# A change to a kernel

A Trainium2 kernel in raw Bass. Each change is traced through the code before it is run; then its result is given, and at the end why.

## The inputs

From the reference program:

~~~python
D_MODEL = 1024
BATCH = 1
SEQ = 256
DEPTH = 2
CHUNK = 64
RMS_EPS = 1e-6
CONV_WIDTH = D_MODEL // 2
SHORT_CONV_K = 3
SB_HEADS = 8
SB_HEAD_DIM = 64
SB_WIDTH = SB_HEADS * SB_HEAD_DIM
Q_BLOCK = 128
EVEN_PROJ = 3 * CONV_WIDTH + 3 * SB_WIDTH
EVEN_MIX = CONV_WIDTH + SB_WIDTH
D_INNER = 2 * D_MODEL
SSM_HEAD_DIM = 64
SSM_HEADS = D_INNER // SSM_HEAD_DIM
SSM_GROUPS = 8
SSM_HPG = SSM_HEADS // SSM_GROUPS
SSM_STATE = 128
SSM_CONV_K = 4
SSM_CONV_DIM = D_INNER + 2 * SSM_GROUPS * SSM_STATE
ODD_PROJ = D_INNER + SSM_CONV_DIM + SSM_HEADS
N_EXPERT_GROUPS = 4
EXPERTS_PER_GROUP = 8
N_EXPERTS = N_EXPERT_GROUPS * EXPERTS_PER_GROUP
TOP_K_EXPERT = 2
EXPERT_FF = 512
MOE_BLOCK = 256
kernel_name = 'hybrid_conv_stickbreak_ssd_hmoe'
~~~

The reference program's inputs, by name, type and shape:

~~~text
x: float32 [1, 256, 1024]
even_w_in: float32 [1, 1024, 3072]
even_conv_w: float32 [1, 3, 512]
even_w_out: float32 [1, 1024, 1024]
odd_in_proj: float32 [1, 1024, 6176]
odd_conv_w: float32 [1, 4, 4096]
odd_conv_b: float32 [1, 4096]
odd_dt_bias: float32 [1, 32]
odd_a_log: float32 [1, 32]
odd_d_skip: float32 [1, 32]
odd_norm_w: float32 [1, 2048]
odd_out_proj: float32 [1, 2048, 1024]
norm_mix: float32 [2, 1024]
norm_ffn: float32 [2, 1024]
router_g_w: float32 [2, 1024, 4]
router_g_b: float32 [2, 4]
router_e_w: float32 [2, 4, 1024, 8]
router_e_b: float32 [2, 4, 8]
expert_w_gate: float32 [2, 32, 1024, 512]
expert_w_up: float32 [2, 32, 1024, 512]
expert_w_down: float32 [2, 32, 512, 1024]
final_norm: float32 [1024]
~~~

## The kernel

This version passes the check below. Parts that the changes do not touch are left out, as marked.

~~~python
from contextlib import ExitStack, contextmanager
import concourse.bass as bass
from concourse import mybir
F32 = mybir.dt.float32
BF16 = mybir.dt.bfloat16
I32 = mybir.dt.int32
ALU = mybir.AluOpType
ACT = mybir.ActivationFunctionType
AX = mybir.AxisListType.X
P = 128
D = 1024
KC = D // P
TT = 2
SEQ = TT * P
EVEN_UNITS = 4
ODD_UNITS = 8
HPG = 4
HD = 64
HEADS = 32
XB0, BB0, CB0 = 2048, 4096, 5120
DT0 = 6144
NE = 32
NG = 4
EPG = 8
# ... lines 25 to 30 stand in the diff
ds = bass.ds
class Chain:
    def __init__(self, eng, sem, base=0):
        self.eng, self.sem, self.base, self.n = eng, sem, base, 0
    def link(self, ins):
        ins.then_inc(self.sem, 1)
        self.n += 1
        self.eng.wait_ge(self.sem, self.base + self.n)
    @contextmanager
    def loop(self, start, end, per):
        first = self.base + self.n
        with self.eng.Fori(start, end) as i:
            self.base, self.n = (i - start) * per + first, 0
            yield i
# ... lines 45 to 65 stand in the diff
                  odd_dt_bias, odd_a_log, odd_d_skip, odd_norm_w, odd_out_proj, norm_mix, norm_ffn,
                  router_g_w, router_g_b, router_e_w, router_e_b, expert_w_gate, expert_w_up,
                  expert_w_down, final_norm, out):
    with ExitStack() as ctx:
        def sb(name, shape, dt=F32):
            return ctx.enter_context(nc.sbuf_tensor(name, shape, dt))
        def ps(name, shape):
            return ctx.enter_context(nc.psum_tensor(name, shape, F32))
        S = {n: ctx.enter_context(nc.semaphore(n)) for n in SEMS}
        h = sb("h", [P, TT, D])
        hs = sb("hs", [P, TT, KC, P])
# ... lines 77 to 84 stand in the diff
        strict = sb("strict", [P, P])
        ones = sb("ones", [P, P])
        zero_bf = sb("zero_bf", [P, 512], BF16)
        iota = sb("iota", [P, NE])
# ... lines 89 to 94 stand in the diff
        nmix = sb("nmix", [P, 2, KC])
        nffn = sb("nffn", [P, 2, KC])
        conv_raw = sb("conv_raw", [P, P])
# ... lines 98 to 101 left out
        dskip = sb("dskip", [P, 16])
        wr = sb("wr", [P, 2, KC, NG + NE])
        rbias = sb("rbias", [P, 2, NG + NE])
# ... lines 105 to 115 stand in the diff
                for k in shape:
# ... lines 117 to 130 stand in the diff
        hidS, gbS, ch = take(SEQ), take(SEQ), take(SEQ + 2)
# ... lines 132 to 138 stand in the diff
        xT = [take(2, SEQ) for _ in range(2)]
# ... lines 140 to 146 left out
        yz, sq = take(2, SEQ), take(2, SEQ)
# ... lines 148 to 154 stand in the diff
        lg = take(TT, NG + NE)
# ... lines 156 to 158 left out
        cnt = take(2 * NE + 8)
# ... lines 160 to 163 left out
        xs = take(KC, QUAD * CAP)
        eg, hb, hT = take(P), take(P), take(P)
        yq = take(QUAD, 256)
        o_sel = take(P, rows=NE)
# ... lines 168 to 174 stand in the diff
        pa, pb, wa, wb = (ps(n, [P, 512]) for n in ("pa", "pb", "wa", "wb"))
        BANKS = [pa, pb, wa, wb]
        pa2, pb2 = (b[:, :].rearrange("p (a b) -> p a b", a=2) for b in (pa, pb))
# ... lines 178 to 181 left out
        GU = [wa[:, 256 * s:256 * s + 256].rearrange("p (g n) -> p g n", g=2) for s in range(2)]
# ... lines 183 to 187 left out
        h_d = x[0].rearrange("(t p) d -> p t d", p=P)
        out_d = out[0].rearrange("(t p) d -> p t d", p=P)
        block = ctx.enter_context(nc.Block())
        @block.sync
        def _(sp_):
            def chunk_even(u, c):
                blocks = (slice(1, 3), slice(0, 4, 3), slice(4, 6))[c]
                if u:
                    sp_.wait_ge((S["gc_hid"], S["gb_q"], S["k_v"])[c], u)
                sp_.dma_start(w_c[c][:, :, :, :], w_in_e[:, :, blocks, P * u:P * u + P]
                              ).then_inc((S["c0_in"], S["c1_in"], S["c2_in"])[c], 16)
            def rows_even(u):
                if u:
# ... lines 201 to 237 stand in the diff
            for c in range(3):
                chunk_even(1, c)
            for u in range(2, EVEN_UNITS):
                for c in range(3):
                    expert_part(0, u - 2, u - 2, c)
# ... lines 243 to 256 stand in the diff
            with sp_.Fori(1, ODD_UNITS - 1) as g:
# ... lines 258 to 273 stand in the diff
            nc.gpsimd.iota(iota[:, :], pattern=[[1, NE]], base=0, channel_multiplier=0,
# ... lines 275 to 288 left out
            chain.link(nc.gpsimd.affine_select(out=group_of[:, :], in_=group_of[:, :], compare_op=ALU.is_ge,
                                               fill=0.0, base=0, pattern=[[-HPG, ODD_UNITS]],
                                               channel_multiplier=1))
# ... lines 292 to 297 stand in the diff
            def af(*a, **k):
                return nc.scalar.activation(*a, **k)
            act.dma_start(nmix[:, :, :], norm_mix.rearrange("l (p k) -> p l k", k=KC)).then_inc(S["par_vec"], 16)
            act.dma_start(conv_raw[:, :], odd_conv_w[0].rearrange("k (t c) -> (k t) c", c=P)).then_inc(S["par_conv"], 16)
            act.dma_start(vec_raw[0:32, :], odd_conv_b[0].rearrange("(t c) -> t c", c=P)).then_inc(S["par_conv"], 16)
            act.dma_start(vec_raw[32:48, :], odd_norm_w[0].rearrange("(t c) -> t c", c=P)).then_inc(S["par_conv"], 16)
            act.dma_start(vec_raw[48:60, :], even_conv_w[0].rearrange("k (t c) -> (k t) c", c=P)).then_inc(S["par_conv"], 16)
            def late_params():
                act.dma_start(nffn[:, :, :], norm_ffn.rearrange("l (p k) -> p l k", k=KC)).then_inc(S["par_wr"], 16)
                for l in range(2):
                    act.dma_start(wr[:, l, :, 0:NG],
                                  router_g_w[l].rearrange("(p k) g -> p k g", k=KC)).then_inc(S["par_wr"], 16)
                    for g in range(NG):
                        act.dma_start(wr[:, l, :, NG + EPG * g:NG + EPG * g + EPG],
                                      router_e_w[l, g].rearrange("(p k) e -> p k e", k=KC)).then_inc(S["par_wr"], 16)
                    act.dma_start(rbias[:, l, 0:NG], router_g_b[l].partition_broadcast(P)).then_inc(S["par_wr"], 16)
                    act.dma_start(rbias[:, l, NG:], router_e_b[l].rearrange("g e -> (g e)").partition_broadcast(P)
                                  ).then_inc(S["par_wr"], 16)
                act.dma_start(dtb[:, :], odd_dt_bias[0].partition_broadcast(P)).then_inc(S["par_head"], 16)
                act.dma_start(alog[:, :], odd_a_log[0].partition_broadcast(P)).then_inc(S["par_head"], 16)
# ... lines 318 to 338 stand in the diff
                    act.wait_ge(S["hs_t"], 4 * n + b + 1)
                    for j in range(2):
                        k = 2 * b + j
                        af(hnT[:, k, :], BANKS[b][:, 256 * j:256 * j + 256], ACT.Identity,
                           scale=wcol[:, k:k + 1]).then_inc(S["hnt_act"], 1)
# ... lines 344 to 390 left out
            def expert_block(q, l, E, j):
                s = j % 2
                act.wait_ge(S["gu_done"], E + 1)
                af(eg, GU[s][:, 0, :], ACT.Exp, scale=-1.0).then_inc(S["gexp"], 1)
                act.wait_ge(S["ht_done"], E + 1)
# ... lines 396 to 402 stand in the diff
                ins.then_inc(S["y_copied"], 1)
            def overflow(k, s):
                act.wait_ge(S["ov_gu"], k + 1)
                af(o_eg, GU[s][:, 0, :], ACT.Exp, scale=-1.0).then_inc(S["ov_exp"], 1)
                act.wait_ge(S["ov_ht"], k + 1)
                af(o_hT, HT_ps, ACT.Copy).then_inc(S["ov_htc"], 1)
                act.wait_ge(S["ov_dn"], k + 1)
                af(o_y, Y_ps, ACT.Copy).then_inc(S["ov_yc"], 1)
# ... lines 411 to 495 left out
        def _(dve):
            chain = Chain(dve, S["dve_chain"])
            v = nc.vector
            link = chain.link
            def newton(r, x, tmp):
                link(v.tensor_tensor(tmp, r, r, ALU.mult))
                link(v.tensor_tensor(tmp, tmp, x, ALU.mult))
# ... lines 503 to 513 stand in the diff
                                st[:, 4, 0:1], None, ALU.mult).then_inc(S["hs_dve"], 1)
                for b in (0, 1):
                    dve.wait_ge(S["hs_t"], 4 * n + b + 1)
                    v.tensor_tensor(hnT[:, 2 * b:2 * b + 2, :], BANKS[b][:, :].rearrange("p (a b) -> p a b", a=2),
# ... lines 518 to 531 stand in the diff
            for m in range(2 * QUAD - 1):
# ... lines 533 to 539 stand in the diff
            dve.wait_ge(S["conv_cols"], 2)
            def even_ch(u):
                dve.wait_ge(S["hid_copied"], u + 1)
                v.tensor_tensor(ch[:, 2:], pa[:, 0:SEQ], hidS, ALU.mult).then_inc(S["ch_done"], 1)
# ... lines 544 to 591 left out
            def one_hot_first(dst, src, m, n, tmp):
# ... lines 593 to 598 left out
                link(v.tensor_tensor(dst, tmp, col(m8[:, 7, :]), ALU.is_equal))
            def bc(a, n):
# ... lines 601 to 607 stand in the diff
                link(v.tensor_tensor(dd[:, :, 0:NG], lg[:, :, 0:NG], bc(gmax, NG), ALU.subtract))
                link(v.tensor_scalar(rt2[:, :, 0:NG], rt2[:, :, 0:NG], BIG, -BIG, ALU.mult, ALU.add))
# ... lines 610 to 626 left out
                link(v.tensor_tensor(oh2, oh2, bc(g2, NE), ALU.mult))
# ... lines 628 to 639 stand in the diff
                base = (NE + 1) * l
# ... lines 641 to 643 left out
                v.tensor_tensor_scan(table[:, base + 1:base + NE + 1], ones[0:1, 0:NE], ov,
                                     cnt[0:1, 2 * NE:2 * NE + 1], ALU.mult, ALU.add).then_inc(S["table_done"], 1)
# ... lines 646 to 649 left out
            def select_quad(q):
                v.tensor_tensor(quad_slots.rearrange("p t (e s) -> p t e s", e=QUAD),
                                iota[:, :].unsqueeze(1).unsqueeze(1).to_broadcast([P, TT, QUAD, CAP]),
                                pos[:, :, ds(q * QUAD, QUAD)].unsqueeze(3).to_broadcast([P, TT, QUAD, CAP]),
                                ALU.is_equal).then_inc(S["quad_sel"], 1)
            def gathered(q, l, half):
                dve.wait_ge(S["gath_done"], q * 2 + (2 * (NE // QUAD + 1) * l + half + 1))
                k = slice(KC // 2 * half, KC // 2 * half + KC // 2)
                v.tensor_tensor(xs[:, k, :], XG, nffn[:, l, k].unsqueeze(2).to_broadcast([P, KC // 2, QUAD * CAP]),
                                ALU.mult).then_inc(S["xs_done"], 1)
# ... lines 660 to 666 stand in the diff
                oc = Chain(dve, S["ovf_chain"], k * 8)
                dve.wait_ge(S["ov_done"], k + 1)
                oc.link(v.tensor_scalar(o_sel, ident[0:NE, ds(e, 1)].to_broadcast([NE, P]), 1.0, None, ALU.mult))
                v.tensor_tensor(o_S, o_iota.unsqueeze(1).to_broadcast([P, TT, CAP]),
                                pos[:, :, ds(e, 1)].to_broadcast([P, TT, CAP]), ALU.is_equal).then_inc(S["ov_sel"], 1)
                dve.wait_ge(S["ov_b"], k + 1)
                oc.link(v.tensor_scalar(o_G4, B_ps[:, 0:SEQ], o_slot, None, ALU.is_equal))
                oc.link(v.tensor_tensor(o_G4, o_G4, B_ps[:, SEQ:], ALU.mult))
                v.tensor_tensor(o_xs, o_XG, nffn[:, l, :].unsqueeze(2).to_broadcast([P, KC, CAP]), ALU.mult
                                ).then_inc(S["ov_x"], 1)
                oc.link(v.tensor_scalar(o_iota, o_iota, float(CAP), None, ALU.add))
                oc.link(v.tensor_scalar(o_slot, o_slot, float(CAP), None, ALU.add))
                dve.wait_ge(S["ov_exp"], k + 1)
                oc.link(v.tensor_scalar(o_eg, o_eg, 1.0, None, ALU.add))
                oc.link(v.reciprocal(o_eg, o_eg))
                oc.link(v.tensor_tensor(o_eg, o_eg, GU[s][:, 0, :], ALU.mult))
                v.tensor_tensor(o_h, o_eg, GU[s][:, 1, :], ALU.mult).then_inc(S["ov_h"], 1)
                assert oc.n == 8
            def moe(l):
                if l == 0:
# ... lines 687 to 694 stand in the diff
                    for j in range(QUAD):
                        s = j % 2
                        e = q * QUAD + j
                        E = e + NE * l
# ... lines 699 to 705 left out
                        v.tensor_tensor(hb, eg, GU[s][:, 1, :], ALU.mult).then_inc(S["h_done"], 1)
# ... lines 707 to 713 left out
                            gathered(q + 1, l, 1)
# ... lines 715 to 727 stand in the diff
                dve.wait_ge(S["z1_exp"], g + 1)
# ... lines 729 to 749 left out
            def group_selector(g):
                v.tensor_scalar(gsel, group_of[:, ds(g, 1)].to_broadcast([HEADS, P]), 1.0, None, ALU.mult).then_inc(S["gsel_done"], 1)
            dve.wait_ge(S["par_head"], 4 * 16)
# ... lines 753 to 759 stand in the diff
            dve.wait_ge(S["alog_exp"], 1)
            link(v.tensor_tensor(dta, dtv, w0.unsqueeze(1).to_broadcast([P, TT, HEADS]), ALU.mult))
            v.tensor_scalar(dta, dta, -1.0, None, ALU.mult).then_inc(S["dt_a"], 1)
            dve.wait_ge(S["cum_done"], 1)
# ... lines 764 to 837 left out
            moe(1)
# ... lines 839 to 849 stand in the diff
            def zero_acc():
                for b in range(4):
                    ins = mm(acc[:, b, :], zero_bf[:, 0:P], zero_bf[:, :], start=True, stop=True,
# ... lines 853 to 859 stand in the diff
                        for t in range(TT):
# ... lines 861 to 868 stand in the diff
                return ins
            def out_project(m, u):
                pe.wait_ge(S["wo_in"], (u + 1) * 16)
                for t in range(TT):
                    for n in range(2):
# ... lines 874 to 880 stand in the diff
            nc.tensor.transpose(pa[:, P:P + 60], vec_raw[:, :], ident[0:60, 0:60]).then_inc(S["conv_raw_t"], 1)
# ... lines 882 to 887 stand in the diff
                    pe.wait_ge(S["kv_copied"], 2 * u)
                project(pa[:, 0:SEQ], w_c[0], 0)
                project(pa[:, SEQ:], w_c[0], 1).then_inc(S["gc_hid"], 1)
# ... lines 891 to 951 left out
            def route(l):
# ... lines 953 to 971 stand in the diff
                    ins = nc.tensor.transpose(wa[0:NE, SEQ + P * t:SEQ + P * t + P], gates[:, t, :], ident[:, :])
                ins.then_inc(S["pos_t"], 1)
            def rows_of(e, l, j):
                pe.wait_ge(S["prep_sel"], e + (NE * l + 1))
# ... lines 976 to 978 left out
            def gather_quad(q, l, half):
                pe.wait_ge(S["quad_sel"], q + ((NE // QUAD + 1) * l + 1))
                if l or half or not isinstance(q, int):
                    pe.wait_ge(S["xs_done"], q * 2 + (2 * (NE // QUAD + 1) * l + half))
                for k in range(KC // 2):
                    for t in range(TT):
# ... lines 985 to 997 stand in the diff
                        ins = mm(Y_ps[32 * c:32 * c + 32, :], ht[:, 32 * j:32 * j + 32],
                                 w_dn[s][:, j, 256 * b:256 * b + 256], start=(j == 0), stop=(j == 3))
                return ins
            def combine_quad():
                for b in range(4):
# ... lines 1003 to 1009 stand in the diff
                        r = slice(32 * c, 32 * c + 32)
# ... lines 1011 to 1017 stand in the diff
                for c in range(KC):
                    for t in range(TT):
# ... lines 1020 to 1048 stand in the diff
                        if l or j:
# ... lines 1050 to 1089 stand in the diff
                    pe.wait_ge(S["x1_silu"], g)
# ... lines 1091 to 1093 left out
                project(pb[:, SEQ:], w_c[1], 1).then_inc(S["x1_done"], 1)
# ... lines 1095 to 1133 left out
            def odd_out(g, p):
# ... lines 1135 to 1141 stand in the diff
            pe.wait_ge(S["csx_done"], 1)
# ... lines 1143 to 1166 left out
def kernel(**inputs):
# ... lines 1168 to 1173 left out
    for name in _INS:
        a = _np.ascontiguousarray(inputs[name])
        arrays[f"in_{name}"] = a
        args.append(nc.dram_tensor(f"in_{name}", a.shape, _mybir.dt.from_np(a.dtype), kind="ExternalInput").ap())
    args.append(nc.dram_tensor("out_0", (1, SEQ, D), _mybir.dt.from_np(_np.dtype("float32")),
# ... lines 1179 to 1182 left out
~~~

## The check

Each version is built for the chip and then run in the instruction-level simulator with its race detector on. The run must end, and the outputs must be finite and agree with the reference within bounds. A version can fail by a data race, a semaphore race, a deadlock, NaN or inf, wrong values, a read of memory that it has not written, or a refusal by the build. The simulator fills memory that was never written with NaN and refuses most reads of bytes that still belong to an earlier tile.

## Change 1, to the kernel above

~~~diff
--- before.py
+++ after.py
@@ -25,6 +25,8 @@
 FF = 512
 QUAD = 4
 CAP = 32
+SLOT = (0, 1, 2, 1)
+NORMS = 5
 MAXB = SEQ // CAP
 EPS = 1e-6
 BIG = 1.0e30
@@ -45,21 +47,20 @@
             assert self.n == per, (self.n, per)
         self.base, self.n = first + (end - start) * per, 0
 SEMS = """
-x_in par_vec par_conv par_head par_row par_wr fnorm_in out_stored
+x_in0 x_in1 par_vec par_conv par_head par_row par_wr fnorm_in out_stored
 consts_pool consts_dve
 c0_in c1_in c2_in wo_in
-gu_in0 gu_in1 dn_in0 dn_in1
+gu_in0 gu_in1 gu_in2 dn_in0 dn_in1 dn_in2
 dve_chain act_chain pool_chain ovf_chain
 conv_raw_t conv_cols
-sum_sq mean_sq rstd_guess hs_dve hs_act hs_t hnt_dve hnt_act h_next zeroed
-mix_acc
+sum_sq mean_sq rstd hs_dve hs_act hs_t hnt_dve hnt_act h_part oproj_t0 y_ready
 gc_hid hid_copied ch_done gb_q gb_copied q_copied k_v kv_copied conv_done
 z_done z_copied z_log sp_done r_done att_in att_exp att_done av_done av_copied oproj
 dt_raw dt_pre dt_exp dt_ln dt_a cum_done cum_used csx_done alog_exp
 z1_done z1_exp z1_silu x1_done x1_tap x1_conv x1_exp x1_silu bc_done bc_tap bc_conv bc_exp bc_silu
 gsel_done csrow_done seg_done decay_done cb_done decay_used xst_done xdt_done y_done yz_done yss_done yms_done yguess mix1_done
 logits route_d route_e mask_done ranks table_done pos_t pg_done
-prep_sel quad_sel b_done g4_done gath_done xs_done gu_done gexp h_done ht_done ht_copied dn_done y_copied comb_done
+prep_sel quad_sel b_done g4_done gath_done xs_done gu_done gexp h_done ht_done ht_copied dn_done y_copied comb_part
 ov_sel ov_b ov_x ov_gu ov_exp ov_h ov_ht ov_htc ov_dn ov_yc ov_done
 """.split()
 def trunk_program(nc, x, even_w_in, even_conv_w, even_w_out, odd_in_proj, odd_conv_w, odd_conv_b,
@@ -77,8 +78,10 @@
         hnT = sb("hnT", [P, KC, SEQ])
         w_gu = [sb(f"w_gu{s}", [P, 2, KC, FF]) for s in range(2)]
         w_dn = [sb(f"w_dn{s}", [P, FF // P, D]) for s in range(2)]
-        w_c = [sb(f"w_c{j}", [P, KC, 2, P]) for j in range(3)]
-        w_o = sb("w_o", [P, 2, D])
+        w_x = sb("w_x", [P, 4, 2 * D])
+        w_c = [w_x[:, j, :].rearrange("p (k a b) -> p k a b", k=KC, a=2) for j in range(3)]
+        w_o = w_x[:, 3, :].rearrange("p (j n) -> p j n", j=2)
+        w_gu.append(w_x[:, :, :].rearrange("p (g a) (k f) -> p g (a k) f", g=2, k=KC // 2))
         ident = sb("ident", [P, P])
         upper = sb("upper", [P, P])
         lower = sb("lower", [P, P])
@@ -89,6 +92,7 @@
         slot_id = sb("slot_id", [P, 1])
         descend = sb("descend", [P, NE])
         one_c = sb("one_c", [P, 1])
+        minus_half = sb("minus_half", [P, TT])
         group_of = sb("group_of", [HEADS, ODD_UNITS])
         rank_of = sb("rank_of", [HEADS, HPG])
         turned = sb("turned", [NE, NE // QUAD, 2 * QUAD - 1])
@@ -105,11 +109,13 @@
         dtb = sb("dtb", [P, HEADS])
         alog = sb("alog", [P, HEADS])
         wdt = sb("wdt", [P, KC, HEADS])
-        st = sb("st", [P, 8, TT])
+        st = sb("st", [P, 6, TT])
         table = sb("table", [1, 2 * (NE + 1)], I32)
         ARENA = 11520
         arena = sb("arena", [P, ARENA])
-        def carve():
+        XDN = ARENA - FF // P * D
+        w_dn.append(arena[:, XDN:].rearrange("p (j n) -> p j n", n=D))
+        def carve(limit):
             at = [0]
             def take(*shape, rows=P):
                 n = 1
@@ -117,14 +123,14 @@
                     n *= k
                 v = arena[0:rows, at[0]:at[0] + n]
                 at[0] += n
-                assert at[0] <= ARENA, at[0]
+                assert at[0] <= limit, at[0]
                 if len(shape) == 2:
                     v = v.rearrange("p (a b) -> p a b", a=shape[0])
                 if len(shape) == 3:
                     v = v.rearrange("p (a b c) -> p a b c", a=shape[0], b=shape[1])
                 return v
             return take
-        take = carve()
+        take = carve(XDN)
         qS = [take(SEQ) for _ in range(2)]
         kS = [take(SEQ) for _ in range(2)]
         vS = [take(TT, P) for _ in range(2)]
@@ -132,7 +138,7 @@
         cacc = take(SEQ)
         zS, lS, sp, att = take(2, 384), take(2, 384), take(2, 384), take(2, 384)
         mix = [take(2, SEQ) for _ in range(2)]
-        take = carve()
+        take = carve(ARENA)
         mix1 = [take(2, SEQ) for _ in range(2)]
         ez = take(2, SEQ)
         sz = [take(2, SEQ) for _ in range(2)]
@@ -148,7 +154,7 @@
         ms, rg, rt = take(SEQ), take(SEQ), take(SEQ)
         dtv, dta, csn = (take(TT, HEADS) for _ in range(3))
         w0, dtw = take(HEADS), take(HEADS)
-        take = carve()
+        take = carve(XDN)
         pos = take(TT, NE + QUAD)
         gates = take(TT, NE)
         mask = take(TT, NE)
@@ -168,7 +174,14 @@
         o_S, o_G4, o_xs = take(TT, CAP), take(SEQ), take(KC, CAP)
         o_eg, o_h, o_hT, o_y = take(P), take(P), take(P), take(256)
         o_iota, o_slot = take(NE), take(1)
-        junk = arena[:, ARENA - D:ARENA]
+        squares = hs[:, :, :, :].rearrange("p t k m -> p t (k m)")
+        def norm_parts(n):
+            if n == 0:
+                return [(t, slice(0, D)) for t in range(TT)]
+            if n % 2:
+                return [(t, slice(512 * c, 512 * c + 512)) for t in range(TT) for c in range(2)]
+            return [(t, slice(256 * c, 256 * c + 256)) for c in range(4) for t in range(TT)]
+        sums = st[:, 0:4, :].rearrange("p a t -> p (a t)").rearrange("p (t a) -> p t a", t=TT)
         fnorm = hnT[:, 0:4, :].rearrange("p a b -> p (a b)")
         y_out = w_c[0][:, :, :, :].rearrange("p k a b -> p (k a b)").rearrange("p (t d) -> p t d", t=TT)
         acc = ps("acc", [P, 4, 512])
@@ -201,37 +214,49 @@
                     sp_.wait_ge(S["oproj"], u)
                 a = w_out_e[P * u:P * u + P]
                 sp_.dma_start(w_o[:, :, :], a).then_inc(S["wo_in"], 16)
-            def chunks_odd(g, first=False):
-                sp_.wait_ge(S["gc_hid"], EVEN_UNITS) if first else sp_.wait_ge(S["z1_done"], g)
+            def chunks_odd(g):
+                if not isinstance(g, int) or g:
+                    sp_.wait_ge(S["z1_done"], g)
                 sp_.dma_start(w_c[0][:, :, :, :].rearrange("p k a b -> p k (a b)"),
                               w_in_o[:, :, ds(g * 256, 256)]).then_inc(S["c0_in"], 16)
-                sp_.wait_ge(S["gb_q"], EVEN_UNITS) if first else sp_.wait_ge(S["x1_done"], g)
+                if not isinstance(g, int) or g:
+                    sp_.wait_ge(S["x1_done"], g)
                 sp_.dma_start(w_c[1][:, :, :, :].rearrange("p k a b -> p k (a b)"),
                               w_in_o[:, :, ds(g * 256 + XB0, 256)]).then_inc(S["c1_in"], 16)
-                sp_.wait_ge(S["k_v"], EVEN_UNITS) if first else sp_.wait_ge(S["bc_done"], g)
+                if not isinstance(g, int) or g:
+                    sp_.wait_ge(S["bc_done"], g)
                 bc = w_in_o[:, :, BB0:DT0].rearrange("p k (a n) -> p k a n", a=2)
                 sp_.dma_start(w_c[2][:, :, :, :], bc[:, :, :, ds(g * P, P)]).then_inc(S["c2_in"], 16)
             def rows_odd(g):
                 sp_.wait_ge(S["oproj"], g + EVEN_UNITS)
                 sp_.dma_start(w_o[:, :, :], w_out_o[:, ds(g * 2, 2), :]).then_inc(S["wo_in"], 16)
-            def slot_free(l, e):
-                sp_.wait_ge(S["dn_done"], e + (NE * l - 1))
-                n = sp_.value_load(table[0:1, ds(e + ((NE + 1) * l - 1), 1)], min_val=0, max_val=2 * NE)
+            def expert_through(l, e):
+                sp_.wait_ge(S["dn_done"], e + (NE * l + 1))
+                n = sp_.value_load(table[0:1, ds(e + ((NE + 1) * l + 1), 1)], min_val=0, max_val=2 * NE)
                 sp_.wait_ge(S["ov_done"], n + 1)
             def expert_part(l, e, s, part):
-                gu, dn = (S["gu_in0"], S["gu_in1"])[s], (S["dn_in0"], S["dn_in1"])[s]
                 w = (expert_w_gate, expert_w_up, expert_w_down)[part][l, ds(e, 1), :, :]
                 if part < 2:
-                    sp_.dma_start(w_gu[s][:, part], w.rearrange("a (p k) f -> p (a k) f", k=KC)).then_inc(gu, 16)
+                    sp_.dma_start(w_gu[s][:, part], w.rearrange("a (p k) f -> p (a k) f", k=KC)
+                                  ).then_inc((S["gu_in0"], S["gu_in1"], S["gu_in2"])[s], 16)
                 else:
-                    sp_.dma_start(w_dn[s][:, :, :], w.rearrange("a (j p) n -> p (a j) n", p=P)).then_inc(dn, 16)
+                    sp_.dma_start(w_dn[s][:, :, :], w.rearrange("a (j p) n -> p (a j) n", p=P)
+                                  ).then_inc((S["dn_in0"], S["dn_in1"], S["dn_in2"])[s], 16)
+            def expert(l, e, j, parts=range(3)):
+                expert_through(l, e - (4, 2, 4, 2)[j])
+                for part in parts:
+                    expert_part(l, e, SLOT[j], part)
             def expert_stream(l):
-                with sp_.Fori(1, NE // 2) as i:
-                    for s in range(2):
-                        slot_free(l, i * 2 + s)
-                        for part in range(3):
-                            expert_part(l, i * 2 + s, s, part)
-            sp_.dma_start(h[:, :, :], h_d).then_inc(S["x_in"], 16)
+                expert(l, QUAD, 0, (0, 1))
+                expert(l, QUAD - 1, QUAD - 1)
+                expert_part(l, QUAD, SLOT[0], 2)
+                for j in range(1, QUAD):
+                    expert(l, QUAD + j, j)
+                with sp_.Fori(2, NE // QUAD) as q:
+                    for j in range(QUAD):
+                        expert(l, q * QUAD + j, j)
+            for t in range(TT):
+                sp_.dma_start(h[:, t, :], h_d[:, t, :]).then_inc((S["x_in0"], S["x_in1"])[t], 16)
             for c in range(3):
                 chunk_even(0, c)
             rows_even(0)
@@ -243,14 +268,20 @@
                     chunk_even(u, c)
                 rows_even(u - 1)
             rows_even(EVEN_UNITS - 1)
-            chunks_odd(0, first=True)
-            rows_odd(0)
+            expert_part(0, 2, 2, 2)
+            sp_.wait_ge(S["gc_hid"], EVEN_UNITS)
+            sp_.wait_ge(S["gb_q"], EVEN_UNITS)
+            expert_part(0, 2, 2, 0)
+            sp_.wait_ge(S["k_v"], EVEN_UNITS)
+            sp_.wait_ge(S["oproj"], EVEN_UNITS)
+            expert_part(0, 2, 2, 1)
             sp_.wait_ge(S["table_done"], 1)
             expert_stream(0)
+            expert_through(0, NE - 2)
+            chunks_odd(0)
+            rows_odd(0)
             for s in range(2):
-                sp_.wait_ge(S["dn_done"], NE - 1 + s)
-                n = sp_.value_load(table[0:1, NE - 1 + s:NE + s], min_val=0, max_val=2 * NE)
-                sp_.wait_ge(S["ov_done"], n + 1)
+                expert_through(0, (NE - QUAD, NE - 1)[s])
                 for part in range(3):
                     expert_part(1, s, s, part)
             chunks_odd(1)
@@ -258,16 +289,25 @@
                 chunks_odd(g + 1)
                 rows_odd(g)
             rows_odd(ODD_UNITS - 1)
+            sp_.wait_ge(S["z1_done"], ODD_UNITS)
+            sp_.wait_ge(S["x1_done"], ODD_UNITS)
+            expert_part(1, 2, 2, 0)
+            sp_.wait_ge(S["bc_done"], ODD_UNITS)
+            sp_.wait_ge(S["oproj"], EVEN_UNITS + ODD_UNITS)
+            expert_part(1, 2, 2, 1)
+            expert_part(1, 2, 2, 2)
             sp_.wait_ge(S["table_done"], 2)
             expert_stream(1)
-            sp_.wait_ge(S["h_next"], 5)
-            sp_.dma_start(out_d, y_out).then_inc(S["out_stored"], 16)
-            sp_.wait_ge(S["out_stored"], 16)
+            for t in range(TT):
+                sp_.wait_ge(S["y_ready"], t + 1)
+                sp_.dma_start(out_d[:, t, :], y_out[:, t, :]).then_inc(S["out_stored"], 16)
+            sp_.wait_ge(S["out_stored"], 16 * TT)
         @block.gpsimd
         def _(pool):
             chain = Chain(pool, S["pool_chain"])
             nc.gpsimd.memset(ones[:, :], 1.0)
             nc.gpsimd.memset(one_c[:, :], 1.0)
+            nc.gpsimd.memset(minus_half[:, :], -0.5)
             nc.gpsimd.memset(ident[:, :], 0.0)
             nc.gpsimd.memset(zero_bf[:, :], 0.0)
             nc.gpsimd.memset(group_of[:, :], 1.0)
@@ -292,6 +332,9 @@
             nc.gpsimd.affine_select(out=group_of[:, :], in_=group_of[:, :], compare_op=ALU.is_ge, fill=0.0,
                                     base=HPG - 1, pattern=[[HPG, ODD_UNITS]],
                                     channel_multiplier=-1).then_inc(S["consts_pool"], 1)
+            for n in range(NORMS):
+                pool.wait_ge(S["mean_sq"], n + 1)
+                nc.gpsimd.tensor_tensor(st[:, 4, :], st[:, 5, :], minus_half[:, :], ALU.pow).then_inc(S["rstd"], 1)
         @block.scalar
         def _(act):
             chain = Chain(act, S["act_chain"])
@@ -318,21 +361,17 @@
                 act.dma_start(wdt[:, :, :], w_in_o[:, :, DT0:DT0 + HEADS]).then_inc(S["par_head"], 16)
                 act.dma_start(skip_row[:, :], odd_d_skip[0].partition_broadcast(P)).then_inc(S["par_head"], 16)
             def norm(n, wcol):
-                if n == 0:
-                    act.wait_ge(S["x_in"], 16)
-                else:
-                    act.wait_ge(S["h_next"], n)
-                for t in range(TT):
-                    ins = af(junk[:, :], h[:, t, :], ACT.Square, accum_out=st[:, 0, t:t + 1])
-                    if t == 0:
-                        chain.link(ins)
+                for i, (t, cols) in enumerate(norm_parts(n)):
+                    if n == 0:
+                        act.wait_ge((S["x_in0"], S["x_in1"])[t], 16)
+                    else:
+                        act.wait_ge(S["h_part"], 4 * n - 3 + (i if n % 2 else i // TT))
+                    c = cols.start // (cols.stop - cols.start)
+                    ins = af(squares[:, t, cols], h[:, t, cols], ACT.Square, accum_out=sums[:, t, c:c + 1])
                 ins.then_inc(S["sum_sq"], 1)
-                act.wait_ge(S["mean_sq"], n + 1)
-                chain.link(af(st[:, 2, :], st[:, 1, :], ACT.Ln))
-                af(st[:, 3, :], st[:, 2, :], ACT.Exp, scale=-0.5).then_inc(S["rstd_guess"], 1)
                 if wcol is None:
                     return
-                act.wait_ge(S["hs_dve"], 2 * n + 1)
+                act.wait_ge(S["rstd"], n + 1)
                 af(hs[:, 1, :, :], h[:, 1, :].rearrange("p (q k) -> p k q", k=KC), ACT.Identity,
                    scale=st[:, 4, 1:2]).then_inc(S["hs_act"], 1)
                 for b in (2, 3):
@@ -396,7 +435,7 @@
                 af(hT, HT_ps, ACT.Copy).then_inc(S["ht_copied"], 1)
                 act.wait_ge(S["dn_done"], E + 1)
                 if j == 0:
-                    act.wait_ge(S["comb_done"], q + (NE // QUAD * l + 1))
+                    act.wait_ge(S["comb_part"], q * 4 + (NE * l + 4))
                 for c in range(4):
                     r = slice(32 * c, 32 * c + 32)
                     ins = af(yq[r, (c + j) % 4, :], Y_ps[r, :], ACT.Copy)
@@ -503,11 +542,10 @@
                 link(v.tensor_scalar(tmp, tmp, -0.5, 1.5, ALU.mult, ALU.add))
             def norm(n, wcol):
                 dve.wait_ge(S["sum_sq"], n + 1)
-                v.tensor_scalar(st[:, 1, :], st[:, 0, :], 1.0 / D, EPS, ALU.mult, ALU.add).then_inc(S["mean_sq"], 1)
-                dve.wait_ge(S["rstd_guess"], n + 1)
-                newton(st[:, 3, :], st[:, 1, :], st[:, 5, :])
-                v.tensor_tensor(st[:, 4, :], st[:, 3, :], st[:, 5, :], ALU.mult).then_inc(S["hs_dve"], 1)
-                dve.wait_ge(S["hs_dve"], 2 * n + 1)
+                parts = 1 if n == 0 else 2 if n % 2 else 4
+                link(v.tensor_reduce(out=st[:, 5, :], in_=sums[:, :, 0:parts], axis=AX, op=ALU.add))
+                v.tensor_scalar(st[:, 5, :], st[:, 5, :], 1.0 / D, EPS, ALU.mult, ALU.add).then_inc(S["mean_sq"], 1)
+                dve.wait_ge(S["rstd"], n + 1)
                 if wcol is None:
                     return
                 v.tensor_scalar(hs[:, 0, :, :], h[:, 0, :].rearrange("p (q k) -> p k q", k=KC),
@@ -518,14 +556,11 @@
                                     wcol[:, 2 * b:2 * b + 2].unsqueeze(2).to_broadcast([P, 2, SEQ]),
                                     ALU.mult).then_inc(S["hnt_dve"], 1)
             def residual_mixer(l):
-                dve.wait_ge(S["oproj"], (EVEN_UNITS, EVEN_UNITS + ODD_UNITS)[l])
                 for t in range(TT):
+                    dve.wait_ge((S["oproj_t0"], S["oproj"])[t], (EVEN_UNITS, EVEN_UNITS + ODD_UNITS)[l])
                     for n in range(2):
-                        ins = v.tensor_tensor(h[:, t, 512 * n:512 * n + 512], h[:, t, 512 * n:512 * n + 512],
-                                              acc[:, 2 * t + n, :], ALU.add)
-                        if t + n < 2:
-                            link(ins)
-                ins.then_inc(S["h_next"], 1)
+                        v.tensor_tensor(h[:, t, 512 * n:512 * n + 512], h[:, t, 512 * n:512 * n + 512],
+                                        acc[:, 2 * t + n, :], ALU.add).then_inc(S["h_part"], 1)
             dve.wait_ge(S["consts_pool"], 1)
             v.tensor_reduce(out=rank_of[:, :], in_=ident[0:HEADS, 0:HEADS].rearrange("p (g r) -> p r g", r=HPG),
                             axis=AX, op=ALU.add).then_inc(S["consts_dve"], 1)
@@ -533,7 +568,7 @@
                 v.tensor_copy(turned[:, :, m:m + 1], ident[0:NE, (QUAD - 1 - m) % QUAD:NE:QUAD].unsqueeze(2))
             v.memset(ch[:, 0:2], 0.0).then_inc(S["consts_dve"], 1)
             v.memset(table[:, 0:1], 0).then_inc(S["ov_done"], 1)
-            v.memset(cnt[:, 0:1], 0.0).then_inc(S["comb_done"], 1)
+            v.memset(cnt[:, 0:1], 0.0).then_inc(S["comb_part"], 4)
             dve.wait_ge(S["conv_raw_t"], 1)
             v.tensor_copy(conv_cols[:, :], pa[:, 0:P]).then_inc(S["conv_cols"], 1)
             v.tensor_copy(vec_cols[:, :], pa[:, P:P + 60]).then_inc(S["conv_cols"], 1)
@@ -601,7 +636,7 @@
                 return a.unsqueeze(2).to_broadcast([P, TT, n])
             def route(l):
                 dve.wait_ge(S["logits"], l + 1)
-                plog = pa[:, 0:P].rearrange("p (t n) -> p t n", t=TT)[:, :, 0:NG + NE]
+                plog = acc[:, 0:TT, 0:NG + NE]
                 link(v.tensor_tensor(lg, plog, rbias[:, l, :].unsqueeze(1).to_broadcast([P, TT, NG + NE]), ALU.add))
                 gmax, m1, m2, gs, s1, g1, g2 = (m8[:, j, :] for j in range(7))
                 one_hot_first(rt2[:, :, 0:NG], lg[:, :, 0:NG], gmax, NG, rt1[:, :, 0:NG])
@@ -628,12 +663,13 @@
                 link(v.tensor_tensor(gates, oh1, oh2, ALU.add))
                 dve.wait_ge(S["ranks"], l + 1)
                 prk = pb[:, 0:2 * NE].rearrange("p (t n) -> p t n", t=TT)
+                cs, ov = cnt[0:1, 0:NE], cnt[0:1, NE:2 * NE]
+                v.tensor_copy(cs, pb[0:1, 2 * NE:3 * NE])
                 link(v.memset(pos[:, :, NE:], -1.0))
                 link(v.tensor_tensor(pos[:, :, 0:NE], prk, mask, ALU.mult))
                 v.tensor_scalar(pos[:, :, 0:NE], pos[:, :, 0:NE], -1.0, None, ALU.add).then_inc(S["mask_done"], 1)
                 dve.wait_ge(S["mask_done"], 2 * l + 2)
-                cs, ov = cnt[0:1, 0:NE], cnt[0:1, NE:2 * NE]
-                link(v.tensor_copy(cs, pb[0:1, 2 * NE:3 * NE]))
+                select_quad(0)
                 link(v.tensor_scalar(ov, cs, float(CAP), None, ALU.is_gt))
                 for b in range(2, MAXB):
                     link(v.scalar_tensor_tensor(ov, cs, float(CAP * b), ov, ALU.is_gt, ALU.add))
@@ -660,7 +696,7 @@
             def slot_gates(q, e, l, b):
                 dve.wait_ge(S["b_done"], e + (NE * l + 1))
                 if b == 0:
-                    dve.wait_ge(S["comb_done"], q + NE // QUAD * l + 1)
+                    dve.wait_ge(S["comb_part"], q * 4 + (NE * l + 4))
                 link(v.tensor_scalar(G4[b], B_ps[:, 0:SEQ], slot_id[:, :], None, ALU.is_equal))
                 v.tensor_tensor(G4[b], G4[b], B_ps[:, SEQ:], ALU.mult).then_inc(S["g4_done"], 1)
             def overflow(e, k, l, s):
@@ -687,8 +723,6 @@
                     dve.wait_ge(S["par_wr"], 15 * 16)
                 norm(2 * l + 1, nffn[:, l, :])
                 route(l)
-                dve.wait_ge(S["pg_done"], l + 1)
-                select_quad(0)
                 gathered(0, l, 0)
                 gathered(0, l, 1)
                 with chain.loop(0, NE // QUAD, QUAD * 6) as q:
@@ -715,13 +749,11 @@
                         with dve.If(k0 < k1):
                             with dve.Fori(k0, k1) as k:
                                 overflow(e, k, l, s)
-                dve.wait_ge(S["comb_done"], NE // QUAD * (l + 1) + 1)
                 for c in range(4):
+                    dve.wait_ge(S["comb_part"], NE * (l + 1) + c + 1)
                     a = h[:, :, 256 * c:256 * c + 256]
-                    ins = v.tensor_tensor(a, a, acc[:, c, :].rearrange("p (t n) -> p t n", t=TT), ALU.add)
-                    if c < 3:
-                        link(ins)
-                ins.then_inc(S["h_next"], 1)
+                    v.tensor_tensor(a, a, acc[:, c, :].rearrange("p (t n) -> p t n", t=TT), ALU.add
+                                    ).then_inc(S["h_part"], 1)
             moe(0)
             norm(2, nmix[:, 1, :])
             def odd_z(g, p):
@@ -753,7 +785,7 @@
             for q in range(2):
                 v.tensor_copy(dskip[64 * q:64 * q + 64, :], skip_row[64 * q:64 * q + 64, q:HEADS:2])
             dve.wait_ge(S["dt_raw"], 1)
-            v.tensor_tensor(dtv, pa[:, 0:TT * HEADS].rearrange("p (t n) -> p t n", t=TT),
+            v.tensor_tensor(dtv, acc[:, 0:TT, 0:HEADS],
                             dtb[:, :].unsqueeze(1).to_broadcast([P, TT, HEADS]), ALU.add).then_inc(S["dt_pre"], 1)
             dve.wait_ge(S["dt_ln"], 1)
             link(v.scalar_tensor_tensor(dtv, dtv, 0.0, dta, ALU.max, ALU.add))
@@ -839,11 +871,8 @@
             norm(4, None)
             dve.wait_ge(S["fnorm_in"], 16)
             for t in range(TT):
-                ins = v.scalar_tensor_tensor(y_out[:, t, :], h[:, t, :], st[:, 4, t:t + 1], fnorm,
-                                             ALU.mult, ALU.mult)
-                if t == 0:
-                    link(ins)
-            ins.then_inc(S["h_next"], 1)
+                v.scalar_tensor_tensor(y_out[:, t, :], h[:, t, :], st[:, 4, t:t + 1], fnorm,
+                                       ALU.mult, ALU.mult).then_inc(S["y_ready"], 1)
         @block.tensor
         def _(pe):
             mm = nc.tensor.matmul
@@ -853,7 +882,7 @@
                              skip_group_check=True)
                 return ins
             def transposes(n):
-                pe.wait_ge(S["hs_dve"], 2 * n + 2)
+                pe.wait_ge(S["hs_dve"], n + 1)
                 pe.wait_ge(S["hs_act"], n + 1)
                 for b in range(4):
                     for j in range(2):
@@ -861,8 +890,16 @@
                             o = BANKS[b][:, 256 * j + P * t:256 * j + P * t + P]
                             ins = nc.tensor.transpose(o, hs[:, t, 2 * b + j, :], ident[:, :])
                     ins.then_inc(S["hs_t"], 1)
-                pe.wait_ge(S["hnt_dve"], 2 * n + 2)
-                pe.wait_ge(S["hnt_act"], 4 * n + 4)
+            def by_tile(n, dst, w):
+                for b in range(4):
+                    if b < 2:
+                        pe.wait_ge(S["hnt_dve"], 2 * n + b + 1)
+                    else:
+                        pe.wait_ge(S["hnt_act"], 4 * n + 2 * b - 2)
+                    for k in (2 * b, 2 * b + 1):
+                        for t in range(TT):
+                            ins = mm(dst[t], hnT[:, k, P * t:P * t + P], w[:, k, :], start=(k == 0), stop=(k == KC - 1))
+                return ins
             def project(dst, w, j, used=None):
                 for k in range(KC):
                     ins = mm(dst, w[:, k, j, :], hnT[:, k, :], start=(k == 0), stop=(k == KC - 1))
@@ -874,7 +911,7 @@
                         for j in range(2):
                             ins = mm(acc[:, 2 * t + n, :], m[:, j, P * t:P * t + P], w_o[:, j, 512 * n:512 * n + 512],
                                      start=False, stop=False, skip_group_check=True)
-                ins.then_inc(S["oproj"], 1)
+                    ins.then_inc((S["oproj_t0"], S["oproj"])[t], 1)
             pe.wait_ge(S["consts_pool"], 1)
             pe.wait_ge(S["par_conv"], 64)
             nc.tensor.transpose(pa[:, 0:P], conv_raw[:, :], ident[:, :])
@@ -882,6 +919,8 @@
             zero_acc()
             pe.wait_ge(S["conv_cols"], 2)
             transposes(0)
+            pe.wait_ge(S["hnt_dve"], 2)
+            pe.wait_ge(S["hnt_act"], 4)
             def even_c0(u):
                 pe.wait_ge(S["c0_in"], 16 * (u + 1))
                 if u:
@@ -953,19 +992,15 @@
                 transposes(2 * l + 1)
                 if l == 0:
                     pe.wait_ge(S["par_wr"], 15 * 16)
-                for t in range(TT):
-                    for k in range(KC):
-                        ins = mm(pa[:, 64 * t:64 * t + NG + NE], hnT[:, k, P * t:P * t + P], wr[:, l, k, :],
-                                 start=(k == 0), stop=(k == KC - 1))
-                ins.then_inc(S["logits"], 1)
-                pe.wait_ge(S["h_next"], 2 * l + 1)
-                zero_acc()
+                pe.wait_ge(S["h_part"], 4 * (2 * l + 1))
+                by_tile(2 * l + 1, [acc[:, t, 0:NG + NE] for t in range(TT)], wr[:, l]).then_inc(S["logits"], 1)
                 pe.wait_ge(S["mask_done"], 2 * l + 1)
                 mm(pb[:, 0:NE], upper[:, :], mask[:, 0, :], start=True, stop=True)
                 mm(pb[:, NE:2 * NE], upper[:, :], mask[:, 1, :], start=True, stop=False)
                 mm(pb[:, NE:2 * NE], ones[:, :], mask[:, 0, :], start=False, stop=True)
                 mm(pb[:, 2 * NE:3 * NE], ones[:, :], mask[:, 0, :], start=True, stop=False)
                 mm(pb[:, 2 * NE:3 * NE], ones[:, :], mask[:, 1, :], start=False, stop=True).then_inc(S["ranks"], 1)
+                zero_acc()
                 pe.wait_ge(S["mask_done"], 2 * l + 2)
                 for t in range(TT):
                     nc.tensor.transpose(wa[0:NE, P * t:P * t + P], pos[:, t, 0:NE], ident[:, :])
@@ -985,13 +1020,15 @@
                         ins = mm(XG[:, k, :], hs[:, t, KC // 2 * half + k, :], quad_slots[:, t, :],
                                  start=(t == 0), stop=(t == TT - 1))
                 ins.then_inc(S["gath_done"], 1)
-            def gate_up(xb, c0, s):
+            def gate_up(xb, c0, J):
+                s = SLOT[J]
                 for k in range(KC):
                     for j in range(4):
-                        ins = mm(GU[s][32 * j:32 * j + 32, :, :], xb[:, k, c0:c0 + CAP], w_gu[s][:, :, k, P * j:P * j + P],
+                        ins = mm(GU[J % 2][32 * j:32 * j + 32, :, :], xb[:, k, c0:c0 + CAP], w_gu[s][:, :, k, P * j:P * j + P],
                                  start=(k == 0), stop=(k == KC - 1))
                 return ins
-            def down(ht, s, turn=0):
+            def down(ht, J, turn=0):
+                s = SLOT[J]
                 for j in range(4):
                     for c in range(4):
                         b = (c + turn) % 4
@@ -1003,7 +1040,7 @@
                     for t in range(TT):
                         ins = mm(acc[:, b, 256 * t:256 * t + 256], G4[b][:, P * t:P * t + P], yq[:, b, :],
                                  start=False, stop=False, skip_group_check=True)
-                return ins
+                    ins.then_inc(S["comb_part"], 1)
             def combine(g4, y):
                 for t in range(TT):
                     for c in range(4):
@@ -1011,7 +1048,7 @@
                         ins = mm(acc[:, c, 256 * t:256 * t + 256], g4[r, P * t:P * t + P], y[r, :],
                                  start=False, stop=False, skip_group_check=True, tile_position=(32 * c, 0))
                 return ins
-            def overflow(k, E, l, s):
+            def overflow(k, E, l, J):
                 pe.wait_ge(S["ov_sel"], k + 1)
                 pe.wait_ge(S["y_copied"], E + 1)
                 mm(B_ps[:, :], o_sel, PG, start=True, stop=True)
@@ -1020,29 +1057,29 @@
                         ins = mm(o_XG[:, c, :], hs[:, t, c, :], o_S[:, t, :], start=(t == 0), stop=(t == TT - 1))
                 ins.then_inc(S["ov_b"], 1)
                 pe.wait_ge(S["ov_x"], k + 1)
-                gate_up(o_xs, 0, s).then_inc(S["ov_gu"], 1)
+                gate_up(o_xs, 0, J).then_inc(S["ov_gu"], 1)
                 pe.wait_ge(S["ov_h"], k + 1)
                 nc.tensor.transpose(HT_ps, o_h, ident[:, :]).then_inc(S["ov_ht"], 1)
                 pe.wait_ge(S["ov_htc"], k + 1)
-                down(o_hT, s).then_inc(S["ov_dn"], 1)
+                down(o_hT, J).then_inc(S["ov_dn"], 1)
                 pe.wait_ge(S["ov_yc"], k + 1)
                 combine(o_G4, o_y).then_inc(S["ov_done"], 1)
             def moe(l):
                 route(l)
+                gather_quad(0, l, 0)
+                gather_quad(0, l, 1)
                 pe.wait_ge(S["pg_done"], l + 1)
                 pe.wait_ge(S["table_done"], l + 1)
-                gather_quad(0, l, 0)
-                gather_quad(0, l, 1)
                 with pe.Fori(0, NE // QUAD) as q:
                     for j in range(QUAD):
-                        s = j % 2
-                        i = q * (QUAD // 2) + j // 2
+                        s = SLOT[j]
+                        n = q * 2 + (2 * (NE // QUAD) * l + j // 2 + 1) if s == 1 else q + (NE // QUAD * l + 1)
                         e = q * QUAD + j
                         E = e + NE * l
-                        pe.wait_ge((S["gu_in0"], S["gu_in1"])[s], i * 32 + (NE // 2 * l + 1) * 32)
+                        pe.wait_ge((S["gu_in0"], S["gu_in1"], S["gu_in2"])[s], n * 32)
                         if j == 0:
                             pe.wait_ge(S["xs_done"], q * 2 + (2 * (NE // QUAD + 1) * l + 2))
-                        gate_up(xs, CAP * j, s).then_inc(S["gu_done"], 1)
+                        gate_up(xs, CAP * j, j).then_inc(S["gu_done"], 1)
                         rows_of(e, l, j)
                         if j == QUAD - 1:
                             gather_quad(q + 1, l, 0)
@@ -1050,40 +1087,38 @@
                             pe.wait_ge(S["y_copied"], E)
                         pe.wait_ge(S["h_done"], E + 1)
                         nc.tensor.transpose(HT_ps, hb, ident[:, :]).then_inc(S["ht_done"], 1)
-                        pe.wait_ge((S["dn_in0"], S["dn_in1"])[s], i * 16 + (NE // 2 * l + 1) * 16)
+                        pe.wait_ge((S["dn_in0"], S["dn_in1"], S["dn_in2"])[s], n * 16)
                         pe.wait_ge(S["ht_copied"], E + 1)
-                        down(hT, s, turn=j).then_inc(S["dn_done"], 1)
+                        down(hT, j, turn=j).then_inc(S["dn_done"], 1)
                         if j == QUAD - 1:
                             gather_quad(q + 1, l, 1)
-                            pe.wait_ge(S["y_copied"], E + 1)
-                            pe.wait_ge(S["g4_done"], E + 1)
-                            combine_quad().then_inc(S["comb_done"], 1)
                         k0 = pe.value_load(table[0:1, ds(e + (NE + 1) * l, 1)], min_val=0, max_val=2 * NE)
                         k1 = pe.value_load(table[0:1, ds(e + ((NE + 1) * l + 1), 1)], min_val=0, max_val=2 * NE)
                         with pe.If(k0 < k1):
                             with pe.Fori(k0, k1) as k:
-                                overflow(k, E, l, s)
+                                overflow(k, E, l, j)
+                        if j == QUAD - 1:
+                            pe.wait_ge(S["y_copied"], E + 1)
+                            pe.wait_ge(S["g4_done"], E + 1)
+                            combine_quad()
             moe(0)
-            transposes(2)
-            pe.wait_ge(S["par_head"], 4 * 16)
-            for t in range(TT):
-                for k in range(KC):
-                    ins = mm(pa[:, HEADS * t:HEADS * t + HEADS], hnT[:, k, P * t:P * t + P], wdt[:, k, :],
-                             start=(k == 0), stop=(k == KC - 1))
-            ins.then_inc(S["dt_raw"], 1)
-            pe.wait_ge(S["h_next"], 2)
-            zero_acc()
-            pe.wait_ge(S["dt_a"], 1)
-            for t in range(TT):
-                mm(pb[:, HEADS * t:HEADS * t + HEADS], upper[:, :], dta[:, t, :], start=True, stop=True)
-                mm(wa[0:HEADS, P * t:P * t + P], dta[:, t, :], upper[:, :], start=True, stop=True)
-            mm(pb[:, 64:96], ones[:, :], dta[:, 0, :], start=True, stop=True).then_inc(S["cum_done"], 1)
             def odd_c0(g):
                 pe.wait_ge(S["c0_in"], g * 16 + 16 * (EVEN_UNITS + 1))
                 if not isinstance(g, int) or g:
                     pe.wait_ge(S["bc_silu"], g)
                 project(pa[:, 0:SEQ], w_c[0], 0)
                 project(pa[:, SEQ:], w_c[0], 1).then_inc(S["z1_done"], 1)
+            transposes(2)
+            pe.wait_ge(S["par_head"], 4 * 16)
+            pe.wait_ge(S["h_part"], 8)
+            by_tile(2, [acc[:, t, 0:HEADS] for t in range(TT)], wdt).then_inc(S["dt_raw"], 1)
+            odd_c0(0)
+            pe.wait_ge(S["dt_a"], 1)
+            for t in range(TT):
+                mm(pb[:, HEADS * t:HEADS * t + HEADS], upper[:, :], dta[:, t, :], start=True, stop=True)
+                mm(wa[0:HEADS, P * t:P * t + P], dta[:, t, :], upper[:, :], start=True, stop=True)
+            mm(pb[:, 64:96], ones[:, :], dta[:, 0, :], start=True, stop=True).then_inc(S["cum_done"], 1)
+            zero_acc()
             def odd_c1(g):
                 pe.wait_ge(S["c1_in"], g * 16 + 16 * (EVEN_UNITS + 1))
                 if not isinstance(g, int) or g:
@@ -1135,7 +1170,6 @@
                 pe.wait_ge(S["mix1_done"], g + 1)
                 out_project(mix1[p], g + EVEN_UNITS)
             pe.wait_ge(S["dt_pre"], 1)
-            odd_c0(0)
             odd_c1(0)
             odd_b(0)
             odd_c(0)
~~~

### Trace

1. The hunks in order.
 - Constants SLOT and NORMS. New semaphores x_in0/1, gu_in2, dn_in2, rstd, h_part, oproj_t0, y_ready, comb_part.
 - w_c, w_o and a third w_gu become views of w_x; minus_half is added; st has 6 rows.
 - w_dn[2] is the arena tail. Two carves are limited to XDN. The squares go into hs.
 - SP: three weight slots, x loaded in halves, output stored in halves.
 - Pool: pow for rstd. ACT and DVE: norm in parts; h_part per piece.
 - DVE route: logits read from acc, cs copied earlier, select_quad(0) earlier; comb_part per bank.
 - PE: by_tile into acc, zero_acc later, SLOT, overflow before combine_quad, odd_c0(0) earlier.

2. Space and views. w_c held 3 x 8 KiB and w_o 8 KiB per partition; w_x is 4 x 2048 x 4 = 32 KiB, so nothing grows. In "p (g a) (k f) -> p g (a k) f", a steps 2048 and k steps 512 with k = 4, so (a k) merges to 8 rows of 512. Part 0 covers w_c[0] and w_c[1]; part 1 covers w_c[2] and w_o. XDN = 11520 - 4096 = 7424. The even carve is 1024 + 512 + 770 + 256 + 3072 + 1024 = 6658, under the limit. Some lines of the expert carve are left out, so its sum cannot be formed.

3. Is slot 2 ever loaded over live weights? In layer 0 part 0 follows gc_hid 4 and gb_q 4, and part 1 follows k_v 4 and oproj 4: the readers of all four pieces. Before layer 1 the waits are z1_done 8, x1_done 8, bc_done 8 and oproj 12. The tail w_dn[2] overlaps only the odd carve; its layer-1 load comes after oproj 12, when all mix1 is consumed. Going back, chunks_odd(0) follows expert_through(0, 30), and 30 is the last j = 2 expert. Closed by those waits.

4. Slot rotation. SLOT gives slot 0 to e = 0, 4, ..., 28; slot 2 to 2, ..., 30; slot 1 to 1, 3, ..., 31. `expert_through(l, e - (4, 2, 4, 2)[j])` names the previous owner: 4 after 0, 3 after 1, 5 after 3, 6 after 2, 31 after 29. It waits dn_done for that expert and the cumulative table entry e + 1 for its overflows. On PE, slot 1 has n = 2q + 1 at j = 1 and 2q + 2 at j = 3; at q = 7, l = 0 that is 16, and layer 1 starts at 17. Slots 0 and 2 run 1..8, then 9..16. Gate and up add 32 per expert, down adds 16. The layer-1 preloads wait for experts 28 and 31. Expert 3's load needs only dn_done 2, and expert 2 is already loaded, so there is no cycle.

5. Norm. sums[t, c] is the flat index 4t + c inside st rows 0 to 3; the reduce reads 1, 2 or 4 columns, each written in that norm. st[:, 5] is written, linked, then updated in place with mean_sq. Pool then writes st[:, 4] and raises rstd; NORMS = 5 covers n = 0..4. minus_half is memset on Pool before consts_pool, and Pool touches only SBUF here. Does the next norm overwrite st early? Its mean_sq needs sum_sq, which ACT issues after its previous use of st[:, 4]; DVE is in its own order behind rstd. The Trainium skill does not say whether GpSimd's tensor_tensor takes pow; that is a residual build risk.

6. Squares overwrite hs. Could PE still read hs for a gather or an overflow? At n = 2 ACT waits h_part 5, which follows comb_part 33. The final combine is now after `overflow(k, E, l, j)` and after gather_quad(q + 1, l, 1), so every hs read precedes it. DVE's hs[:, 0] write follows rstd, hence sum_sq, and the Trainium skill's ScalarE queue is strict FIFO. hs_dve is now once per norm, matching n + 1.

7. h_part. Mixer 0 gives 1..4, moe 0 gives 5..8, mixer 1 gives 9..12, moe 1 gives 13..16. ACT waits 4n - 3 + i for odd n, in the mixer's (t, n) order, and 4n - 3 + i // 2 for n = 2 and 4, matching columns 256c for both t. oproj_t0 covers acc banks 0 and 1 while PE writes 2 and 3, so by the bank rule in the Trainium skill's PSUM page there is no collision.

8. comb_part. It starts at 4. Combine q in layer l moves it from 4 + 4q + 32l, the value ACT and DVE wait for before reusing yq and G4. The last combine starts at 32(l + 1), so bank c is complete at 32(l + 1) + c + 1, as DVE waits. Overflow sums into acc come before these increments. The initial increment of 4 on a compute instruction departs from the Trainium skill's overview, which says compute semaphores go by 1; the builder's view is unseen.

9. acc reuse. by_tile waits h_part 4, 12 or 8 before writing acc banks 0 and 1, and hnt_dve 2n + b + 1, hnt_act 4n + 2 and 4n + 4 per bank. The two interleaved groups are in different banks. zero_acc follows mask_done 2l + 1 in route and dt_a in the odd part, both after DVE's read. Its start=True rewrites all 512 columns, so the narrow groups leave no residue.

10. Early gather. PE may gather before pg_done. wa still holds PG for ACT then, but GU fills wa, so XG, of 512 columns, is elsewhere; its definition is left out. If it is pb, the cs read must be finished: the copy now precedes mask_done 2l + 2, on which PE waits. cs itself is unlinked, but the linked memset behind it on DVE's FIFO queue is waited on. select_quad reads pos after that same wait.

11. odd_c0(0) writes pa after by_tile has seen both DVE halves of hnT copied, so pa's transposes are consumed; dt now lives in acc. c0_in 80 is the fifth load. y_out overlays w_x after DVE has seen the last combine, and each half is stored after its y_ready.

12. Forecast. The riskiest new access is squares over hs, closed by overflow and gathers preceding combine_quad; the shared w_x is next, closed by the SP waits. No printed line leaves a fault; the hidden carve sizes, pow and the increment of 4 remain. It should pass.

Verdict before the run: it passes the check (chance of passing: 79 in 100).

### Result

The version passed the check.

## Why change 1 passed

A near version failed with a data race:

~~~text
PsumBankConflict: PSUM bank conflict (core 0): PE WRITE(pb) and the earlier DVE READ(pb) both use PSUM bank 5, partitions 0-31, and nothing orders them: the earlier instruction is DVE instruction #115 and engine PE is only synchronized with DVE instructions through #114.
Prior Instruction I-1686 : DVE TensorCopy out=[dt.float32@arena_set+576:[[11520, 1], [1, 32]]] in=[dt.float32@pb_set+64:[[512, 1], [1, 32]]]  update:S[dve_chain]++1
[cut]
~~~

From that version to this one:

~~~diff
--- before.py
+++ after.py
@@ -664,4 +664,6 @@
                 dve.wait_ge(S["ranks"], l + 1)
                 prk = pb[:, 0:2 * NE].rearrange("p (t n) -> p t n", t=TT)
+                cs, ov = cnt[0:1, 0:NE], cnt[0:1, NE:2 * NE]
+                v.tensor_copy(cs, pb[0:1, 2 * NE:3 * NE])
                 link(v.memset(pos[:, :, NE:], -1.0))
                 link(v.tensor_tensor(pos[:, :, 0:NE], prk, mask, ALU.mult))
@@ -669,6 +671,4 @@
                 dve.wait_ge(S["mask_done"], 2 * l + 2)
                 select_quad(0)
-                cs, ov = cnt[0:1, 0:NE], cnt[0:1, NE:2 * NE]
-                link(v.tensor_copy(cs, pb[0:1, 2 * NE:3 * NE]))
                 link(v.tensor_scalar(ov, cs, float(CAP), None, ALU.is_gt))
                 for b in range(2, MAXB):
~~~

The place closest to breaking is bank `pb` in the expert routing. `v.tensor_copy(cs, pb[0:1, 2 * NE:3 * NE])` reads it, and the early gather, with XG likely in `pb`, soon writes it. Before this change `pe.wait_ge(S["table_done"], l + 1)` stood ahead of `gather_quad(0, l, 0)`; the table is built after the copy, so that wait protected it. The change moves the wait behind both gathers, and moves `select_quad(0)`, whose `quad_sel` used to be raised after all of `route(l)` on DVE, to a point before the table is built.

In the near version the copy came after `select_quad(0)`. The message fits: the copy is DVE #115, and PE is synchronized through #114, likely `select_quad(0)`, whose `quad_sel` the gather awaits. A PE write to bank 5 then has nothing ordering it after the read.

Here the copy comes before the instruction that raises `mask_done`. PE waits `mask_done` for 2l + 2 before the pos transposes, and `quad_sel` before the gather, so the copy lies behind both. It has no link of its own; for PE the later DVE instruction that raises `mask_done` to 2l + 2 covers it, and for DVE's own read of cs the linked memset behind it does.

The rule is the message's, matching the PSUM page: two engines on one bank and quadrant must be ordered.

On a chip. No chip run of this version is shown, and a pass in the simulator leaves that open.

The trace in hindsight. The forecast was right. Step 10 decided it: "the copy now precedes mask_done 2l + 2, on which PE waits". It rested on the left-out XG definition ("If it is pb"); the near message makes `pb` likely. Step 12 ranked hs as riskiest, while the near failure was in `pb`.

Step 4 is false in "Expert 3's load needs only dn_done 2": `expert_through` also waits `ov_done` for n + 1, and SP waits on expert 0 earlier for expert 4's gate and up. Those concern experts 0 and 1, so no cycle follows. The other counts recompute: 6658, 80, 33, slot 1 starting layer 1 at 17.

The pass settles, for build and simulator, the hidden carve sizes, `ALU.pow` on Pool and the increment of 4.

To carry over. When a change moves a PE wait behind work that rewrites a PSUM bank, check that every other engine's read of that bank precedes an increment PE still waits for, including small copies placed after the last such increment.
